# A change to a kernel

A Trainium2 kernel in Tile. Each change is traced through the code before it is run; then its result is given, and at the end why.

## The inputs

From the reference program:

~~~python
D_MODEL = 2048
BATCH = 1
SEQ = 256
DEPTH = 2
N_META = 16
N_MIXERS = 2
N_RWKV = (DEPTH + 1) // 2
N_GLA = DEPTH // 2
D_FF = 4 * D_MODEL
NORM_EPS = 1e-6
RW_HEAD = 64
RW_HEADS = D_MODEL // RW_HEAD
RW_DECAY_LORA = 96
RW_AAA_LORA = 96
RW_MV_LORA = 64
RW_GATE_LORA = 256
RW_GN_EPS = 64e-5
GLA_HEADS = 4
GLA_DK = D_MODEL // 2
GLA_DV = D_MODEL
GLA_HK = GLA_DK // GLA_HEADS
GLA_HV = GLA_DV // GLA_HEADS
GLA_GATE_LORA = 16
GLA_TAU = 16.0
GLA_CHUNK = 64
GLA_HEAD_EPS = 1e-5
GLA_IN = 2 * GLA_DK + 2 * GLA_DV + GLA_GATE_LORA
kernel_name = 'meta_rwkv7_gla_sqrelu_hybrid'
_drawn_inputs = setup_inputs
def setup_inputs(seed: int = 0) -> dict:
    key = jax.random.key(seed)
    ks = iter(jax.random.split(key, 48))
    f32 = jnp.float32
    D = D_MODEL
    def nrm(shape, scale):
        return jax.random.normal(next(ks), shape, f32) * scale
    def unif(shape, lo, hi):
        return jax.random.uniform(next(ks), shape, f32, lo, hi)
    return {
        'x': nrm((BATCH, SEQ, D), 1.0),
        'meta': nrm((N_META, D), 1.0),
        'norm_mix': 1.0 + nrm((DEPTH, D), 0.05),
        'norm_mlp': 1.0 + nrm((DEPTH, D), 0.05),
        'norm_f': 1.0 + nrm((D,), 0.05),
        'mlp_w1': nrm((DEPTH, D, D_FF), D ** -0.5),
        'mlp_w2': nrm((DEPTH, D_FF, D), D_FF ** -0.5),
        'rw_mix': unif((N_RWKV, 6, D), 0.0, 1.0),
        'rw_w_rkv': nrm((N_RWKV, 3, D, D), D ** -0.5),
        'rw_w0': unif((N_RWKV, D), -6.0, -0.5),
        'rw_w1': nrm((N_RWKV, D, RW_DECAY_LORA), D ** -0.5),
        'rw_w2': nrm((N_RWKV, RW_DECAY_LORA, D), 0.5 * RW_DECAY_LORA ** -0.5),
        'rw_a0': nrm((N_RWKV, D), 0.1),
        'rw_a1': nrm((N_RWKV, D, RW_AAA_LORA), D ** -0.5),
        'rw_a2': nrm((N_RWKV, RW_AAA_LORA, D), RW_AAA_LORA ** -0.5),
        'rw_v0': nrm((N_RWKV - 1, D), 0.1),
        'rw_v1': nrm((N_RWKV - 1, D, RW_MV_LORA), D ** -0.5),
        'rw_v2': nrm((N_RWKV - 1, RW_MV_LORA, D), RW_MV_LORA ** -0.5),
        'rw_g1': nrm((N_RWKV, D, RW_GATE_LORA), D ** -0.5),
        'rw_g2': nrm((N_RWKV, RW_GATE_LORA, D), RW_GATE_LORA ** -0.5),
        'rw_k_k': 0.85 + nrm((N_RWKV, D), 0.05),
        'rw_k_a': 1.0 + nrm((N_RWKV, D), 0.05),
        'rw_r_k': nrm((N_RWKV, RW_HEADS, RW_HEAD), 0.1),
        'rw_ln_w': 1.0 + nrm((N_RWKV, D), 0.05),
        'rw_ln_b': nrm((N_RWKV, D), 0.01),
        'rw_w_o': nrm((N_RWKV, D, D), D ** -0.5),
        'gla_w_in': nrm((N_GLA, D, GLA_IN), D ** -0.5),
        'gla_w_a2': nrm((N_GLA, GLA_GATE_LORA, GLA_DK), GLA_GATE_LORA ** -0.5),
        'gla_b_a': nrm((N_GLA, GLA_DK), 0.1),
        'gla_gn_w': 1.0 + nrm((N_GLA, GLA_DV), 0.05),
        'gla_w_o': nrm((N_GLA, GLA_DV, D), GLA_DV ** -0.5),
    }
def setup_inputs(seed=0):
    import zlib
    import numpy as np
    out = dict(_drawn_inputs(seed))
    spreads = {}
    factors = {'rw_w1': 3.741, 'rw_w2': 3.787, 'rw_ln_b': 8.0, 'gla_b_a': 3.003, 'gla_gn_w': 3.212}
    for name, (base, spread) in spreads.items():
        noise = np.random.default_rng([zlib.crc32(name.encode()), seed]).standard_normal(out[name].shape)
        drawn = base * np.exp(spread * noise) if base else spread * noise
        out[name] = __import__('jax').numpy.asarray(drawn.astype(out[name].dtype))
    for name, factor in factors.items():
        out[name] = (out[name] * factor).astype(out[name].dtype)
    return out
~~~

## The kernel

This version passes the check below. Parts that the changes do not touch are left out, as marked.

~~~python
from contextlib import ExitStack
import numpy as np
import concourse.bass as bass
import concourse.tile as tile
from concourse import mybir
from concourse._compat import with_exitstack
F32 = mybir.dt.float32
F32R = mybir.dt.float32r
AF = mybir.ActivationFunctionType
ALU = mybir.AluOpType
AX = mybir.AxisListType
PSUM = bass.MemoryType.PSUM
DRAM = bass.MemoryType.DRAM
P = 128
D = 2048
KT = D // P
NMETA = 16
SEQ = 256
T = NMETA + SEQ
TQ = 320
FF = 4 * D
NHB = FF // D
HEAD = 64
NG = 4
C = 64
NC4 = 4
DECAY = float(np.exp(-0.5))
NORM_EPS = 1e-6
GN_EPS = 64e-5
HK = 256
HV = 512
GH = 4
TAU = 16.0
HEAD_EPS = 1e-5
VEC = ["norm_mix0", "norm_mix1", "norm_mlp0", "norm_mlp1", "norm_f", "mix0", "mix1", "mix2", "mix3",
       "mix4", "mix5", "w0", "a0", "k_k", "k_a", "r_k", "ln_w", "ln_b", "gn_w"]
VI = {n: i for i, n in enumerate(VEC)}
class Kern:
    def __init__(self, ctx, tc, ap):
        self.ctx, self.tc, self.nc, self.ap = ctx, tc, tc.nc, ap
        self.cp = ctx.enter_context(tc.tile_pool(name="cp", bufs=1))
        self.wp = ctx.enter_context(tc.tile_pool(name="wp", bufs=1))
        self.ps = ctx.enter_context(tc.tile_pool(name="ps", bufs=1, space=PSUM))
        self.dp = ctx.enter_context(tc.tile_pool(name="dp", bufs=1, space=DRAM))
        self.uid = 0
        self.hp = ctx.enter_context(tc.tile_pool(name="hp", bufs=1))
        self.xp = ctx.enter_context(tc.tile_pool(name="xp", bufs=1))
        self.hres = self.t(self.hp, [P, KT, T], "hres")
        self.raw_bufs, self.hi_bufs = 3, 2
        self.split_parts = 1
    def nm(self, s):
        self.uid += 1
        return f"{s}_{self.uid}"
    def t(self, pool, shape, tag, bufs=1, dt=F32):
        return pool.tile(shape, dt, tag=tag, bufs=bufs, name=self.nm(tag))
    def xs(self, pool):
        if pool is not self.xp:
            return [self.t(pool, [P, 2, T], "x", KT, F32R) for _ in range(KT)]
        pairs = [self.t(pool, [P, 4, T], "x", KT // 2, F32R) for _ in range(KT // 2)]
        return [p[:, 2 * i : 2 * i + 2] for p in pairs for i in range(2)]
    def pt(self, tag, bufs):
        return self.ps.tile([P, 512], F32, tag=tag, bufs=bufs, name=self.nm(tag))
    def pj(self):
        return self.pt("pj", 2)
    def pm(self):
        return self.pt("pm", 1)
    def ptr(self):
        return self.pt("pt", 2)
    def pry(self):
        return self.pt("pry", 1)
    def pu(self):
        return self.pt("pu", 2)
    def vec(self, name, j):
        c = VI[name] * KT + j
        return self.vecs[:, c : c + 1]
    def consts(self):
# ... lines 77 to 79 left out
        self.ident = self.cst[:, 0:128]
        self.bones = self.cst[:, 128:256]
        self.ones = self.cst[:, 256:384]
        self.maskA = self.cst[:, 384:512]
        self.maskR = self.cst[:64, 512:576]
        self.cent = self.cst[:, 576:704]
        nv = len(VEC) * KT + 8
        self.vecs = self.t(self.cp, [P, nv], "vecs")
        nc.sync.dma_start(self.vecs, ap["vecs"])
        self.b_a = self.vecs[:, len(VEC) * KT :]
        self.omka = self.t(self.cp, [P, KT], "omka")
        c = VI["k_a"] * KT
# ... lines 92 to 96 left out
        for e in (NORM_EPS, GN_EPS, HEAD_EPS):
            x = self.t(self.cp, [P, 1], f"eps{len(self.eps)}")
            nc.vector.memset(x, e)
            self.eps[e] = x
# ... lines 101 to 114 left out
    def mm3(self, out, hi, lo, ws, xh, xl, first, last):
        nc = self.nc
        nc.tensor.matmul(out, hi[:, ws], xh, start=first, stop=False)
        nc.tensor.matmul(out, hi[:, ws], xl, start=False, stop=False)
        nc.tensor.matmul(out, lo[:, ws], xh, start=False, stop=last)
    def proj(self, srcs, x, n, off=0, bank=None):
        ps = bank() if bank else self.pj()
        nk = 8 * len(srcs)
        for i, s in enumerate(srcs):
            hi, lo = self.wload(s)
            for j in range(8):
                kt = 8 * i + j
                xt = x[kt]
                self.mm3(ps[:, :n], hi, lo, slice(j * P, (j + 1) * P), xt[:, 0, off : off + n],
                         xt[:, 1, off : off + n], kt == 0, kt == nk - 1)
        return ps[:, :n]
    def projw(self, srcs, x, off=0):
        nc = self.nc
        ps = self.pj()
        wide = ps.rearrange("p (a t) -> p a t", a=2)
        nk = 8 * len(srcs)
        for i, s in enumerate(srcs):
            hi, lo = self.wload(s)
# ... lines 138 to 143 left out
    def joined(self, pool, halves):
        nc = self.nc
        a, b = halves
        c = self.t(pool, [P, SEQ], "cj", 2)
        nc.scalar.copy(c, b)
        nc.vector.tensor_tensor(out=c, in0=a, in1=c, op=ALU.add)
        return c
    def addto(self, h, halves):
        for a in halves:
            self.nc.vector.tensor_tensor(out=h, in0=a, in1=h, op=ALU.add)
    def proj32(self, srcs, x, n):
        nc = self.nc
        ps = self.pj()
        for i, s in enumerate(srcs):
            with self.tc.high_priority(offset=2000):
                raw = self.t(self.wp, [P, 1024], "raw", self.raw_bufs)
                nc.sync.dma_start(raw, s)
            for j in range(8):
                kt = 8 * i + j
                nc.tensor.matmul(ps[:, :n], raw[:, j * P : (j + 1) * P], x(kt), start=kt == 0, stop=kt == 8 * len(srcs) - 1)
        return ps[:, :n]
    def rstd_from(self, pool, ss, n, scale, eps, tag, bufs=1):
        nc = self.nc
        r = self.t(pool, [P, n], tag, bufs)
        nc.scalar.activation(r, ss, AF.Ln, scale=scale, bias=self.eps[eps])
        nc.scalar.activation(r, r, AF.Exp, scale=-0.5)
        return r
    def prep(self, tmp, kt, h, gname, xt, acc, n):
        nc = self.nc
        g = self.vec(gname, kt)
        nc.scalar.mul(xt[:, 0, :n], h, g)
        nc.vector.scalar_tensor_tensor(out=xt[:, 1, :n], in0=h, scalar=g, in1=xt[:, 0, :n].bitcast(F32),
                                       op0=ALU.mult, op1=ALU.subtract)
        self.sqacc(tmp, kt, h, acc, n)
    def sqacc(self, tmp, kt, h, acc, n, bufs=1):
        nc = self.nc
        if kt == 0:
            nc.scalar.activation(acc[:, :n], h, AF.Square)
        else:
            sq = self.t(tmp, [P, T], "sq", bufs)
            nc.scalar.activation(sq[:, :n], h, AF.Square)
            nc.vector.tensor_tensor(out=acc[:, :n], in0=acc[:, :n], in1=sq[:, :n], op=ALU.add)
    def accstd(self, pool, acc, n, tag="acc", bufs=1):
        ss = self.pm()
        self.nc.tensor.matmul(ss[:, :n], self.ones, acc[:, :n], start=True, stop=True)
        return self.rstd_from(pool, ss[:, :n], n, 1.0 / D, NORM_EPS, tag, bufs)
    def mlp(self, layer, x, rstd, hres, off, done):
# ... lines 191 to 193 left out
        with ExitStack() as es:
            hp = es.enter_context(tc.tile_pool(name=f"hid{layer}", bufs=1, side="right", reuse_waits="tile"))
            def up(b):
                hid = []
                for f in range(KT):
                    src = [w1[b * KT + f, i] for i in range(2)]
                    ps = self.joined(hp, self.projw(src, x)) if n == SEQ else self.proj(src, x, n)
                    z = self.t(hp, [P, T], "z", 2)[:, :n]
                    nc.vector.scalar_tensor_tensor(out=z, in0=ps, scalar=0.0, in1=rstd, op0=ALU.max, op1=ALU.mult)
                    s = self.t(hp, [P, T], "s", 2)[:, :n]
                    nc.scalar.activation(s, z, AF.Square)
                    ht = self.t(hp, [P, 2, T], "h", 2 * KT, F32R)
                    nc.scalar.copy(ht[:, 0, :n], s)
                    nc.vector.tensor_tensor(out=ht[:, 1, :n], in0=s, in1=ht[:, 0, :n].bitcast(F32), op=ALU.subtract)
                    hid.append(ht)
                return hid
            def down(b, hid):
                for f in range(KT):
                    src = [w2[f, 2 * b + i] for i in range(2)]
                    self.addto(hres[:, f, off:], self.projw(src, hid) if n == SEQ else [self.proj(src, hid, n)])
                    if b == NHB - 1:
                        done(f)
# ... lines 216 to 221 left out
    def rwkv(self, done):
        nc, tc, ap = self.nc, self.tc, self.ap
        tt = lambda o, a, b, op=ALU.mult: nc.vector.tensor_tensor(out=o, in0=a, in1=b, op=op)
        hres = self.hres
        outer = ExitStack()
        rp = outer.enter_context(tc.tile_pool(name="rw", bufs=1, reuse_waits="tile"))
        gs = [self.t(rp, [P, T], f"gs{i}") for i in range(2)]
        cad = self.t(self.dp, [KT, P, 2 * T], "cad")
        bkd, ard = (self.t(self.dp, [5, P, KT, 2 * C], n) for n in ("bkd", "ard"))
        rr = [self.t(rp, [P, T], f"r{i}") for i in range(KT)]
        WC = self.t(rp, [P, KT, NC4], "WC")
        early = ExitStack()
        ep = early.enter_context(tc.tile_pool(name="early", bufs=1, side="right", reuse_waits="tile"))
        early2 = ExitStack()
        e2 = early2.enter_context(tc.tile_pool(name="early2", bufs=1, side="right", reuse_waits="tile"))
# ... lines 237 to 247 left out
        for kt in range(0, KT, 2):
            sq = acc if kt == 0 else self.t(ep, [P, 2, T], "bk", 2)
            nc.scalar.activation(sq, d[:, kt : kt + 2], AF.Square)
            if kt:
                tt(acc, acc, sq, ALU.add)
        ss = self.pm()[:, :T]
        for i in range(2):
            nc.tensor.matmul(ss, self.ones, acc[:, i], start=i == 0, stop=i == 1)
        rstd = self.rstd_from(ep, ss, T, 1.0 / D, NORM_EPS, "sq", 2)
        def mixed(o, kt, i):
            nc.vector.scalar_tensor_tensor(out=o, in0=d[:, kt], scalar=self.vec(f"mix{i}", kt), in1=hnp[:, kt, 1:],
                                           op0=ALU.mult, op1=ALU.add)
        def hl(mt, xm):
            nc.scalar.copy(mt[:, 0], xm)
            tt(mt[:, 1], xm, mt[:, 0].bitcast(F32), ALU.subtract)
        def mix1(i, mt, kt):
            xm = self.t(e2, [P, T], "xm", 2)
            mixed(xm, kt, i)
            hl(mt, xm)
        def mix(i, pool):
            out = [self.t(pool, [P, 2, T], "x", KT, F32R) for _ in range(KT)]
            for kt in range(KT):
                mix1(i, out[kt], kt)
            return out
        def mix32(i, pool):
            x = [self.t(pool, [P, 2, T], "x", KT) for _ in range(KT // 2)]
            for kt in range(KT):
                mixed(x[kt // 2][:, kt % 2], kt, i)
            return lambda kt: x[kt // 2][:, kt % 2]
        wr, wk, wv = (ap[f"w_rkv{i}"] for i in range(3))
        lw = ap["lora1"]
        pair = lambda w, f: [w[f, 0], w[f, 1]]
        NR = KT // 2
        om0 = self.t(ep, [P, KT], "om0")
# ... lines 282 to 284 left out
        xr = self.xs(self.xp)
        pss = [f()[:, :T] for f in (self.pj, self.pj, self.ptr, self.ptr, self.pm, self.pu, self.pry, self.pu)]
        for kt in range(KT):
            nc.vector.scalar_tensor_tensor(out=hnp[:, kt, 1:], in0=d[:, kt], scalar=self.vec("norm_mix0", kt),
# ... lines 289 to 299 left out
        for f in range(NR):
            nc.scalar.copy(rr[f], pss[f])
        xw = mix32(1, ep)
        xa = mix32(4, ep)
        tc.keep_in_program_order(nc.scalar.preload_act_table_set("sigmoid_and_others"))
        for f in (NR, NR + 1):
            nc.scalar.copy(rr[f], self.proj(pair(wr, f), xr, T))
        tw = self.t(e2, [P, T], "tw")
        nc.scalar.activation(tw, self.proj32(pair(lw, 0), xw, T), AF.Tanh)
        ta = self.t(e2, [P, T], "ta")
        nc.scalar.copy(ta, self.proj32(pair(lw, 1), xa, T))
        def lora(f):
            l2 = self.t(e2, [96, 2, P], "l2", 2)
            nc.sync.dma_start(l2, ap["lora2"][f])
            st = self.t(ep, [P, 2, T], "ca", 2)
            zw, za = self.pm(), self.pry()
            nc.tensor.matmul(zw[:, :T], l2[:, 0], tw[:96], start=True, stop=True)
            nc.tensor.matmul(za[:, :T], l2[:, 1], ta[:96], start=True, stop=True)
            sg = self.t(ep, [P, T], "iW", 2)
            nc.scalar.activation(sg, zw[:, :T], AF.Sigmoid, bias=self.vec("w0", f))
            nc.scalar.activation(st[:, 1], za[:, :T], AF.Sigmoid, bias=self.vec("a0", f))
            nc.vector.tensor_tensor_scan(out=st[:, 0], data0=m64, data1=sg, initial=0.0, op0=ALU.mult, op1=ALU.add)
            nc.sync.dma_start(cad[f], st.rearrange("p a t -> p (a t)"))
        xg = mix32(5, ep)
        for f in range(NR + 2, KT):
            nc.scalar.copy(rr[f], self.proj(pair(wr, f), xr, T))
            if f == NR + 2:
                for i in range(2):
# ... lines 328 to 331 left out
        tc.keep_in_program_order(nc.scalar.preload_act_table_set("natural_log_exp_and_others"))
        five = lambda x: x[:, :TQ].rearrange("p (c t) -> p c t", c=5)
        bks, ars = ([self.t(ep, [P, 5, 2, C], n, 2) for _ in range(2)] for n in ("bk", "ar"))
        kks, iWs = ([self.t(ep, [P, TQ], n, 2) for _ in range(2)] for n in ("kk", "iW"))
# ... lines 336 to 344 left out
        left = ExitStack()
        slot = lambda tag, n: self.t(self.wp if tag in ("hi", "lo", "raw") else self.xp if tag == "x" else lp, [P, n], tag,
                                     dict(ring=2, hi=2, lo=2, raw=self.raw_bufs, x=KT // 2)[tag])
        order = [(c, g) for g in range(4) for c in range(2)] + [(c, g) for c in (2, 3) for g in range(4)]
        order += [(4, g) for g in range(4)]
        loaded = []
        def uload(c, g):
            t = slot("ring", 1024).rearrange("p (a f n) -> p a f n", a=2, f=4)
            for i, d in enumerate((bkd, ard)):
                nc.sync.dma_start(t[:, i], d[c][:, 4 * g : 4 * g + 4])
            return t
        def more():
            if order:
                loaded.append((uload(*order[0]), *order.pop(0)))
        for f in range(KT):
            r = rr[f]
            bk, ar, kk, iW, kx, Wf = (b[f % 2] for b in (bks, ars, kks, iWs, kxs, Wfs))
            W = Wf[:, 1:]
            ps = self.proj(pair(wk, f), xk, T, bank=self.ptr if f % 2 else None)
            ca = self.t(ep, [P, 2, T], "ca", 2)
            nc.sync.dma_start(ca.rearrange("p a t -> p (a t)"), cad[f])
            sq = self.t(ep, [P, T], "sq", 2)
            nc.scalar.activation(W[:, :T], ca[:, 0], AF.Exp, scale=-DECAY)
            nc.scalar.activation(iW[:, :T], ca[:, 0], AF.Exp, scale=DECAY)
            nc.scalar.mul(kk[:, :T], ps, self.vec("k_k", f))
            nc.scalar.activation(sq, kk[:, :T], AF.Square)
            kn = kx[:, 0, :T]
            nc.scalar.activation(kn, ca[:, 1], AF.Identity, scale=self.vec("k_a", f), bias=self.omka[:, f : f + 1])
            ss = self.pm()[:, :T]
            nc.tensor.matmul(ss, self.bones, sq, start=True, stop=True)
            nc.scalar.activation(sq, ss, AF.Ln, bias=self.tiny)
            nc.scalar.activation(sq, sq, AF.Exp, scale=-0.5)
            tt(kn, ps, kn)
            nc.vector.scalar_tensor_tensor(out=kk[:, :T], in0=sq, scalar=1e12, in1=kk[:, :T], op0=ALU.min, op1=ALU.mult)
            tt(ar[:, :, 0], five(kk), five(Wf))
            nc.scalar.copy(ar[:, :, 0, 0], kk[:, ::C])
            tt(kx[:, 1, :T], kk[:, :T], ca[:, 1])
            tt(bk.rearrange("p c s t -> p s c t"), kx.rearrange("p s (c t) -> p s c t", c=5),
               five(iW).unsqueeze(1).to_broadcast([P, 2, 5, C]))
            nc.sync.dma_start(bkd[:, :, f].rearrange("c p n -> p c n"), bk.rearrange("p c s t -> p c (s t)"))
            tt(ar[:, :4, 1], r[:, : 4 * C].rearrange("p (c t) -> p c t", c=4), W[:, : 4 * C].rearrange("p (c t) -> p c t", c=4))
            tt(ar[:, 4, 1, : T - 4 * C], r[:, 4 * C :], W[:, 4 * C : T])
            nc.sync.dma_start(ard[:, :, f].rearrange("c p n -> p c n"), ar.rearrange("p c s t -> p c (s t)"))
            nc.vector.scalar_tensor_tensor(out=r, in0=r, scalar=self.vec("r_k", f), in1=kn, op0=ALU.mult, op1=ALU.mult)
            nc.scalar.copy(WC[:, f], W[:, C - 1 : 4 * C : C])
            if f == 3:
                xv = self.xs(self.xp)
                for kt in range(KT):
                    mix1(3, xv[kt], kt)
                early2.close()
                lp = left.enter_context(tc.tile_pool(name="rec0", bufs=1, reuse_waits="tile"))
                AMs = [self.t(lp, [P, 32, P], f"AM{c}") for c in range(2)]
                more()
                more()
        early.close()
        rec = ExitStack()
        kp = rec.enter_context(tc.tile_pool(name="rec", bufs=1, side="right", reuse_waits="tile"))
        AMs += [self.t(kp, [P, 32, P], f"AM{c}") for c in range(2, NC4)]
        AMr = self.t(kp, [64, 32, 64], "AMr")
        TA, X, T2 = (self.t(kp, [P, 32, 32], n) for n in ("TA", "X", "T2"))
        X4 = self.t(kp, [64, 16, 32], "X4")
        sb = self.t(kp, [P, KT, HEAD], "S")
        amof = lambda c: AMs[c] if c < NC4 else AMr
        def scores(t, c, g, bank):
            n = C if c < NC4 else 32
            pv = [bank().rearrange("p (h m) -> p h m", h=4)[: 2 * n, :, : 2 * n] for _ in range(2)]
            for p in range(4):
                for q in range(2):
                    rows = slice(64 * q, 64 * q + 64)
                    ar = t[rows, 1, p].rearrange("p (s t) -> p s t", s=2)[:, :, :n]
                    for u in range(2):
                        nc.tensor.matmul(pv[q][n * u : n * u + n, p], t[rows, 0, p, C * u : C * u + n], ar,
                                         start=True, stop=True)
            pe(0.95)
            return lambda: mask(c, g, pv, n)
        def mask(c, g, pv, n):
            mk = self.maskA if c < NC4 else self.maskR
            for q in range(2):
                dve(0.69 if c < NC4 else 0.41)
                tt(amof(c)[:, 8 * g + q : 8 * g + 8 : 2], pv[q], mk.unsqueeze(1).to_broadcast([2 * n, 4, 2 * n]))
        upd = lambda n: self.t(kp, [P, 256], "upd", 1)[:, :n]
        cost = lambda n: 0.155 + 0.00103 * n
        clock = [0.0, 0.0]
        todo = []
        def pe(us):
            clock[0] += us
            fill()
        def dve(us):
            clock[1] = max(clock) + us
        def fill(all=False):
            while todo:
                if todo[0][1] is None:
                    todo[0][1] = next(todo[0][0], "end")
                c = todo[0][1]
                if c == "end":
                    todo.pop(0)
                    continue
                if not all and clock[1] + c > clock[0]:
                    return
                clock[1] = max(clock[1], clock[0] - 2.0) + c
                todo[0][1] = None
        def eliminate(X, n, rows):
            k = rows.stop - rows.start
            x = X[rows]
            for s in range(1, n - 1):
                a, m = n - 1 - s, s
                yield 2 * cost(a * m)
                w = upd(a * m)[rows].rearrange("p (a b) -> p a b", a=a)
                tt(w, x[:, s + 1 : n, s : s + 1].to_broadcast([k, a, m]), x[:, s : s + 1, :m].to_broadcast([k, a, m]))
                tt(x[:, s + 1 : n, :m], x[:, s + 1 : n, :m], w, ALU.add)
        def invert(i):
            bands = [(2 * i + a, b) for a in range(2) for b in range(2)]
            diag = lambda c, u: AMs[c][64 + 32 * u : 96 + 32 * u, :, 32 * u : 32 * u + 32]
            halves = (slice(0, 16), slice(16, 32))
            for b, (c, u) in enumerate(bands):
                nc.scalar.copy(TA[32 * b : 32 * b + 32], diag(c, u))
            for k in halves:
                yield 0.7
                nc.vector.transpose(X[:, k], TA.rearrange("p h t -> p t h")[:, k])
            nc.gpsimd.memset(X.rearrange("p a b -> p (a b)")[:, ::33], 1.0)
            yield from eliminate(X, 32, slice(0, P))
            for k in halves:
                yield 0.7
                nc.vector.transpose(T2.rearrange("p h s -> p s h")[:, k], X.rearrange("p t s -> p s t")[:, k])
            for k in halves:
                yield 0.7
                nc.vector.transpose(TA.rearrange("p h t -> p t h")[:, k], X[:, k])
            for b, (c, u) in enumerate(bands):
                nc.scalar.copy(diag(c, u), TA[32 * b : 32 * b + 32])
            nc.scalar.copy(X[64:96], T2[0:32])
        def invert_short():
            a = AMr[32:64, :, 0:16].rearrange("p h t -> p t h")
            yield 0.7
            nc.vector.transpose(X4[32:64], a)
            nc.gpsimd.memset(X4[32:64].rearrange("p a b -> p (a b)")[:, ::33], 1.0)
            yield from eliminate(X4, 16, slice(32, 64))
            yield 0.7
            nc.vector.transpose(a, X4[32:64])
        def merge1(i, banks):
            for a in range(2):
                am, t11, qs, pq = AMs[2 * i + a], (X, T2)[a], (TA, X)[a], banks[a]()
                for h in range(32):
                    o, k = 32 * (h % 4), 32 * (h // 4)
                    nc.tensor.matmul(pq[o : o + 32, k : k + 32], am[64:96, h, 32:64], t11[64:96, h], start=True, stop=True)
                for j in range(4):
                    nc.scalar.copy(qs[96:128, j::4], pq[32 * j : 32 * j + 32, :256].rearrange("p (h t) -> p h t", h=8))
        def merge2(i, banks):
            for a in range(2):
                am, qs, pq = AMs[2 * i + a], (TA, X)[a], banks[a]()
                for h in range(32):
                    o, k = 32 * (h % 4), 32 * (h // 4)
                    nc.tensor.matmul(pq[o : o + 32, k : k + 32], qs[96:128, h], am[96:128, h, 32:64], start=True, stop=True)
                for j in range(4):
                    nc.scalar.copy(am[64:96, j::4, 32:64], pq[32 * j : 32 * j + 32, :256].rearrange("p (h t) -> p h t", h=8))
        half = lambda x: x.rearrange("p (h v) -> p h v", h=8)
        uvs, ras, bkts, rys, BKz, ARz, pSs = {}, {}, {}, {}, {}, {}, {}
        def geom(c):
            full = c < NC4
            n = C if full else 32
            lo, up = slice(0, n), slice(n, 2 * n)
            return full, n, C if full else T - NC4 * C, amof(c), lo, up, (up, lo)
        def bload(z, c):
            BKz[z] = slot("ring", 1024).rearrange("p (f n) -> p f n", f=8)
            nc.sync.dma_start(BKz[z], bkd[c][:, 8 * z : 8 * z + 8])
        def aload(z, c):
            ARz[z, c] = slot("x", 1024).rearrange("p (f n) -> p f n", f=8)
            nc.sync.dma_start(ARz[z, c], ard[c][:, 8 * z : 8 * z + 8])
        def centre(z, c, tags):
# ... lines 513 to 515 left out
            for i, x in enumerate(uv):
                uvs[z, c + i] = x
            if not full:
                nc.gpsimd.memset(uv[0][: 2 * n], 0.0)
            pvs = [self.ptr() for _ in range(2)]
            for j, pv in enumerate(pvs):
                for p in range(4):
                    nc.tensor.matmul(pv[:w, p * P : p * P + P], hres[:, 8 * z + 4 * j + p, c * C : c * C + w], self.cent,
                                     start=True, stop=True)
            pe(1.95)
            for i, x in enumerate(uv):
                for j, pv in enumerate(pvs):
                    nc.scalar.copy(x[:nr, 8 * j : 8 * j + 8], half(pv[i * C : i * C + nr]))
        def keys(z, c):
            bkts[z] = slot("lo", 1024).rearrange("p (f n) -> p f n", f=8)
            for j in range(2):
                pb = self.ptr()
                for p in range(4):
                    nc.tensor.transpose(pb[:, p * P : p * P + P], BKz[z][:, 4 * j + p], self.ident)
                nc.scalar.copy(bkts[z][:, 4 * j : 4 * j + 4], pb.rearrange("p (f n) -> p f n", f=4))
            pe(1.05)
        def sides(z, c):
            full, n, nr, am, lo, up, at = geom(c)
            ra, uv = ras[z, c], uvs[z, c]
            nc.scalar.mul(uv[up, 0::2], ra[at[0]], -1.0)
            dve(0.65)
            nc.vector.tensor_scalar(out=uv[up, 1::2], in0=ra[at[1]], scalar1=-1.0, scalar2=None, op0=ALU.mult)
        def inner1(z, c, i):
            full, n, nr, am, lo, up, at = geom(c)
            nc.tensor.matmul(ras[z, c][at[i % 2], i // 2], am[:n, 16 * z + i, :n], uvs[z, c][:n, i], start=i < 2,
                             stop=c == 0 and i > 13)
        def inner(z, c):
            ras[z, c] = half(self.pj())
            for i in range(16):
                inner1(z, c, i)
            pe(1.0)
        def state(z, c):
            full, n, nr, am, lo, up, at = geom(c)
            AR, ra = ARz[z, c], ras[z, c]
            ry = rys[z, c] = half((self.pry if z else self.pm)())
            def a_part(p, q):
                rows = slice(64 * q, 64 * q + 64)
                nc.tensor.matmul(ra[at[q], p], AR[rows, p, :n], sb[rows, 8 * z + p], start=False, stop=p == 7)
            def r_part(p, q):
                rows = slice(64 * q, 64 * q + 64)
                nc.tensor.matmul(ry[rows, p, :nr], sb[rows, 8 * z + p], AR[rows, p, C : C + nr], start=p == 0, stop=False)
# ... lines 562 to 565 left out
            else:
                for part in (a_part, r_part):
                    for p in range(8):
                        for q in range(2):
                            part(p, q)
            pe(1.1)
            sides(z, c)
        def solve(z, c):
            full, n, nr, am, lo, up, at = geom(c)
            uv, pu = uvs[z, c], half(self.pu())
            nu = n if full else 16
# ... lines 577 to 579 left out
            for p in range(8):
                for i in (2 * p, 2 * p + 1):
                    o = n * (1 - i % 2)
                    nc.tensor.matmul(pu[o : o + nu, p], am[up, 16 * z + i, :nu], uv[up, i], start=True, stop=True)
                for i in (2 * p, 2 * p + 1) if both else ():
                    inner1(z, c + 1, i)
            pe(1.1)
            nc.scalar.copy(uv[n : n + nu, 0::2], pu[n : n + nu])
            dve(0.65)
            nc.vector.tensor_copy(uv[n : n + nu, 1::2], pu[0:nu])
            if c == 3:
                for i in range(16):
                    inner1(z, 4, i)
                pe(1.0)
        def learn(z, c):
            uv, pS = uvs[z, c], half(self.pu())
            for i in range(16):
                k = slice(64 * (i % 2), 64 * (i % 2) + 64)
                nc.tensor.matmul(pS[k, i // 2], bkts[z][:, i // 2, k], uv[:, i], start=i < 2, stop=i > 13)
            s, w = sb[:, 8 * z : 8 * z + 8], WC[:, 8 * z : 8 * z + 8, c].unsqueeze(2).to_broadcast([P, 8, HEAD])
            pe(1.05)
            if c:
                dve(0.69)
                tt(s, pS, s, ALU.add)
            dve(0.69)
            tt(s, s if c else pS, w)
        def emit(z, c):
            full, n, nr, am, lo, up, at = geom(c)
            uv, ry = uvs[z, c], rys[z, c] if c else half((self.pry if z else self.pm)())
            for i in range(16):
                k = slice(64 * (i % 2), 64 * (i % 2) + 64)
                nc.tensor.matmul(ry[k, i // 2, :nr], uv[: 2 * n, i], am[: 2 * n, 16 * z + i, n : n + nr],
                                 start=c == 0 and i < 2, stop=i > 13)
            pe(1.05)
            nc.scalar.copy(hres[:, 8 * z : 8 * z + 8, c * C : c * C + nr], ry[:, :, :nr])
        gw = lambda f: AMs[0 if f < 15 else 1].rearrange("p a b -> p (a b)")[:, f % 15 * T : f % 15 * T + T]
        g2s = {}
        def gate(f):
            if f % 4 == 0:
                g2s[f // 4] = slot("raw", 1024).rearrange("p (f i n) -> p f i n", f=4, i=2)
                nc.sync.dma_start(g2s[f // 4], ap["g2"][f : f + 4].rearrange("f p i n -> p f i n"))
            pg = self.ptr()[:, :T]
            for i in range(2):
                nc.tensor.matmul(pg, g2s[f // 4][:, f % 4, i], gs[i], start=i == 0, stop=i == 1)
            pe(1.0)
            nc.scalar.copy(gw(f), pg)
        def bonus(f):
            dve(0.5)
            nc.vector.scalar_tensor_tensor(out=rr[f], in0=rr[f], scalar=self.vec("ln_b", f), in1=gw(f), op0=ALU.add,
                                           op1=ALU.mult)
        yo = []
        ys = {}
        def variance(f):
            sq = ys[f] = self.t(kp, [P, T], "ysq", 3)
            nc.scalar.activation(sq, hres[:, f], AF.Square)
            va = self.pm()[:, :T]
            nc.tensor.matmul(va, self.bones, sq, start=True, stop=True)
            nc.scalar.activation(sq, va, AF.Ln, scale=1.0 / HEAD, bias=self.eps[GN_EPS])
            nc.scalar.activation(sq, sq, AF.Exp, scale=-0.5)
        def scaled(f):
            sq = ys[f]
            nc.vector.scalar_tensor_tensor(out=sq, in0=hres[:, f], scalar=self.vec("ln_w", f), in1=sq, op0=ALU.mult,
                                           op1=ALU.mult)
            nc.sync.dma_start(hres[:, f], ap["hT"][:, f])
            tt(sq, sq, gw(f))
            tt(sq, sq, rr[f], ALU.add)
            nc.scalar.copy(yo[f][:, 0], sq)
        def low(f):
            tt(yo[f][:, 1], ys[f], yo[f][:, 0].bitcast(F32), ALU.subtract)
        srcs = [s for f in range(KT) for s in pair(wv, f)] + [ap["rw_oK"][k] for k in range(KT)]
        weights = []
        def ahead():
            if srcs:
                weights.append(self.wload(srcs.pop(0)))
        def v_proj(f):
            ps = self.pj()[:, :T]
            for i in range(2):
                hi, lo = weights.pop(0)
                for j in range(8):
                    if j == 3 and (f, i) != (KT - 1, 1):
                        ahead()
                    kt = 8 * i + j
                    self.mm3(ps, hi, lo, slice(j * P, j * P + P), xv[kt][:, 0], xv[kt][:, 1], kt == 0, kt == KT - 1)
                    yield
            nc.scalar.copy(hres[:, f], ps)
        def unit():
            m = scores(*loaded.pop(0), self.pu if len(order) % 2 else self.ptr)
            more()
            return m
        self.split_parts = 2
        ahead()
        with tc.manual_schedule(engines={mybir.EngineType.PE, mybir.EngineType.DVE}):
            later, when = [], 0
            at, step = dict(), 0
            for f in range(KT):
                for s in (4, 12) if f < 4 else (12,):
                    at[16 * f + s] = f
            mstep = None
            for f in range(KT):
                for _ in v_proj(f):
                    step += 1
                    pe(0.376)
                    if step % 8 == 4 and step < 16 * KT - 4:
                        dve(1.38)
                    for x in [x for x in later if x[0] <= step]:
                        later.remove(x)
                        x[1]()
                    if step in at:
                        later.append((step + 2, unit()))
                        if step % 16 == 12:
                            rk = (self.pry if f % 2 else self.pm)()[:, :T]
                            nc.tensor.matmul(rk, self.bones, rr[f], start=True, stop=True)
                            pe(0.66)
                            later.append((16 * f + 17, lambda f=f, rk=rk: (dve(0.44), tt(rr[f], rk, hres[:, f]))))
                    if step == 64:
                        later.append((68, lambda: todo.append([invert(0), None])))
                    if step > 68 and not todo and mstep is None:
                        mstep = step + 12
                    if step == mstep:
                        merge1(0, (self.ptr, self.ptr))
                        pe(1.4)
                    if mstep and step == mstep + 4:
                        merge2(0, (self.ptr, self.ptr))
                        pe(1.4)
                    if mstep and step == max(mstep + 6, 194):
                        todo.append([invert(1), None])
                    if step == 249:
                        bload(0, 0)
                        centre(0, 0, ("x", "x"))
                    if step == 252:
                        keys(0, 0)
            for x in later:
                x[1]()
            if mstep is None or mstep + 6 >= 16 * KT:
                raise RuntimeError(f"{mstep}")
            print("merge", mstep, clock)
            inner(0, 0)
            sides(0, 0)
            bload(1, 0)
            centre(1, 0, ("x", "x"))
            aload(0, 1)
            aload(1, 1)
            for c in range(5):
                if c:
                    state(0, c)
                    learn(1, c - 1)
                    emit(1, c - 1)
                    if c < 3:
                        aload(1, c + 1)
                if c < 3:
                    bload(0, c + 1)
                solve(0, c)
                if c:
                    state(1, c)
                else:
                    inner(1, 0)
                    sides(1, 0)
                if c < NC4:
                    keys(1, c)
                    learn(0, c)
                emit(0, c)
                solve(1, c)
                if c < 3:
                    bload(1, c + 1)
                    keys(0, c + 1)
                    if c:
                        aload(0, c + 1)
                if c == 0:
                    for z in range(2):
                        centre(z, 2, ("x", "hi"))
                if c == 1:
                    for f in range(8):
                        gate(f)
                    print("B1", clock, len(todo))
                    fill(True)
                    merge1(1, (self.ptr, self.ptr))
                    pe(1.4)
                    gate(8)
                    gate(9)
                    merge2(1, (self.ptr, self.ptr))
                    pe(1.4)
                    todo.append([invert_short(), None])
                if c == 2:
                    for z in range(2):
                        centre(z, 4, ("x",))
                    for f in range(10):
                        bonus(f)
                if c == 3:
                    fill(True)
                    aload(0, 4)
                    aload(1, 4)
            ahead()
            yo += self.xs(self.xp)
            gate(10)
            emit(1, 4)
            variance(0)
            gate(11)
            variance(1)
            gate(12)
            scaled(0)
            variance(2)
            gate(13)
            low(0)
            gate(14)
            gate(15)
            ahead()
            scaled(1)
            NB = 7
            pss = [b()[:, :T] for b in (self.pj, self.pj, self.ptr, self.ptr, self.pu, self.pu, self.pry)]
            for kt in range(KT):
                if kt + 3 < KT:
                    variance(kt + 3)
                if kt + 2 < KT:
                    if kt + 2 > 9:
                        bonus(kt + 2)
                    scaled(kt + 2)
                if kt + 1 < KT:
                    low(kt + 1)
                hi, lo = weights.pop(0)
                for f in range(NB):
                    self.mm3(pss[f], hi, lo, slice(f * P, f * P + P), yo[kt][:, 0], yo[kt][:, 1], kt == 0, kt == KT - 1)
                if kt < KT - 2:
                    ahead()
        rec.close()
        left.close()
        self.split_parts = 1
        for f in range(KT):
            ps = pss[f] if f < NB else self.proj(pair(ap["rw_o"], f), yo, T)
            tt(hres[:, f], ps, hres[:, f], ALU.add)
            done(f)
        outer.close()
    def gla(self, x, rstd, hres, done):
        nc, tc, ap = self.nc, self.tc, self.ap
        tt = lambda o, a, b, op=ALU.mult: nc.vector.tensor_tensor(out=o, in0=a, in1=b, op=op)
        es = ExitStack()
        gp = es.enter_context(tc.tile_pool(name="gla", bufs=1, side="right", reuse_waits="tile"))
        win = ap["gla_in"]
        pair = lambda f: [win[f, 0], win[f, 1]]
        gc = self.t(gp, [P, 832], "gc")
        nc.sync.dma_start(gc, ap["gcst"])
        mG = gc[:, 0:T]
        mk = [gc[:, 272:528], gc[:, 528:784], gc[:16, 784 : 784 + 48]]
        mk2 = self.t(gp, [16, 64], "mk2")
        nc.sync.dma_start(mk2, ap["gmask2"])
# ... lines 824 to 832 left out
        KX = [self.t(gp, [P, 2, ext[i]], f"KX{i}") for i in range(4)]
        for i in range(4):
            nc.gpsimd.memset(KX[i][:, :, NMETA + C * (i + 1) :], 0.0)
        VV = [[self.t(gp, [P, 3, HV], f"V{n}{i}", 1, F32R) for n in "hl"] for i in range(2)]
# ... lines 837 to 839 left out
        A = self.t(gp, [P, 3, 2, SEQ], "A", 1, F32R)
        nc.gpsimd.memset(A[:, 2].bitcast(F32), 0.0)
        def hl(h, l, src):
            nc.scalar.copy(h, src)
            tt(l, src, h.bitcast(F32), ALU.subtract)
        for hd in range(GH):
            Q = self.t(gp, [P, 2, SEQ], "Q", 2)
            pzs = []
            for dt in range(2):
                j = 2 * hd + dt
                pzs.append((self.pry if dt else self.pm)()[:, :T])
                nc.tensor.matmul(pzs[dt], wa2[:, j * P : (j + 1) * P], za, start=True, stop=True)
            for dt in range(2):
                j, pz = 2 * hd + dt, pzs[dt]
# ... lines 854 to 878 left out
                for i in range(4):
                    b0 = NMETA + C * i
                    kx = KX[i][:, dt]
                    cur, prv = slice(b0, b0 + C), slice(max(b0 - C, 0), b0)
                    tt(kx[:, cur], ks[:, cur], enb[:, cur])
                    tt(kx[:, prv], ks[:, prv], dec[:, prv])
                    if i:
                        nc.vector.tensor_scalar(out=kx[:, : prv.start], in0=KX[i - 1][:, dt, : prv.start],
                                                scalar1=eb[:, b0 - 1 : b0], scalar2=None, op0=ALU.mult)
            VH, VL = VV[hd % 2]
            for v in range(4):
# ... lines 890 to 930 left out
            hl(ah[:, 0], ah[:, 1], acc)
            ss = self.pry()
            for i in range(2):
                nc.tensor.matmul(ss[:, :SEQ], onesr, ah[:, i], start=i == 0, stop=i == 1)
# ... lines 935 to 950 left out
        for f in range(KT):
            self.addto(hres[:, f, NMETA:], self.projw([ap["gla_o"][f, i] for i in range(2)], oT))
            done(f)
        es.close()
@with_exitstack
def trunk(ctx, tc, ap):
    K = Kern(ctx, tc, ap)
    nc = tc.nc
    out, hres = ap["out"], K.hres
    st = {}
    def operand(gname, off, pool):
        def f(kt):
            if kt == 0:
                p = pool()
                st["x"] = K.xs(p)
                st["acc"] = K.t(K.sp, [P, T], "acc")
            K.prep(K.sp, kt, hres[:, kt, off:], gname, st["x"][kt], st["acc"], T - off)
        return f
    def x2():
        K.x2p = K.sp = ctx.enter_context(tc.tile_pool(name="x2", bufs=1, side="right", reuse_waits="tile"))
        return K.x2p
    K.rwkv(operand("norm_mlp0", 0, x2))
    rstd = K.accstd(K.sp, st["acc"], T)
    K.mlp(0, st["x"], rstd, hres, 0, operand("norm_mix1", 0, lambda: K.xp))
    rstd = K.accstd(K.sp, st["acc"], T)
    K.gla(st["x"], rstd, hres, operand("norm_mlp1", NMETA, lambda: K.xp))
    rstd = K.accstd(K.sp, st["acc"], SEQ)
    def last(kt):
        if kt == 0:
            st["acc"] = K.t(K.sp, [P, T], "acc")
        h = hres[:, kt, NMETA:]
        K.sqacc(K.sp, kt, h, st["acc"], SEQ)
        nc.scalar.mul(h, h, K.vec("norm_f", kt))
    K.mlp(1, st["x"], rstd, hres, NMETA, last)
    rstd = K.accstd(K.sp, st["acc"], SEQ)
    for a, b in ((0, 2), (2, 5), (5, 8), (8, 11), (11, 14), (14, 16)):
        h = hres[:, a:b, NMETA:]
        nc.vector.tensor_tensor(out=h, in0=h, in1=rstd[:, :SEQ].unsqueeze(1).to_broadcast([P, b - a, SEQ]), op=ALU.mult)
        nc.sync.dma_start(out[:, a:b], h)
def _tiles(w):
    k, f = w.shape
    return np.ascontiguousarray(w.reshape(k // 1024, 8, P, f // P, P).transpose(3, 0, 2, 1, 4)).reshape(
        f // P, k // 1024, P, 1024)
def _pad(w, cols):
    out = np.zeros((w.shape[0], cols), w.dtype)
    out[:, : w.shape[1]] = w
    return out
def _cols(v):
    return v.reshape(-1, P).T
def _consts():
    s, t = np.arange(C)[:, None], np.arange(C)[None, :]
    lt, le = (s < t).astype(np.float32), (s <= t).astype(np.float32)
    blk = lambda a, b: np.block([[a, b], [-a, b]])
    cst = np.zeros((P, 704), np.float32)
    cst[:, 0:128] = np.eye(P)
# ... lines 1006 to 1013 left out
    g[:, :T] = ((tok - NMETA) % C != 0) & (tok != 0)
    caus = (tok[:, None] <= (np.arange(SEQ) + NMETA)[None, :]).astype(np.float32)
    g[:, 272:528] = caus[0:128]
    g[:, 528:784] = caus[128:256]
    return cst, np.ascontiguousarray(m64), g, np.ascontiguousarray(caus[256:272, 192:256])
def kernel(**inputs):
# ... lines 1020 to 1054 left out
    ap = {k: nc.dram_tensor(k + "_d", v.shape, _mybir.dt.from_np(v.dtype), kind="ExternalInput").ap()
          for k, v in arr.items()}
    ap["out"] = nc.dram_tensor("out_d", (P, KT, n), F32, kind="ExternalOutput").ap()
# ... lines 1058 to 1060 left out
    o = r.results[0]["out_d"].transpose(1, 0, 2).reshape(D, n).T
    return np.ascontiguousarray(o)[None]
~~~

## The check

Each version is built for the chip and then run in the instruction-level simulator with its race detector on. The run must end, and the outputs must be finite and agree with the reference within bounds. A version can fail by a data race, a semaphore race, a deadlock, NaN or inf, wrong values, a read of memory that it has not written, or a refusal by the build. The simulator fills memory that was never written with NaN and refuses most reads of bytes that still belong to an earlier tile. Tile gives a tile its slot at its first write; tiles of one tag take their slots in the order in which the code first writes them, while other ready work may be reordered; a deadlock over slots is found when the kernel is built. The race detector takes semaphore waits and drains, with what follows from them, as order. Queue order serves between TensorE's matmuls and transposes, except in the row-tile case below; on another engine it does not order a compute instruction's write after an earlier compute instruction's read, whatever the distance. It also counts as data races, when nothing orders them, two engines on one PSUM bank and 32-partition quadrant, reads included; two matmuls from different row tiles of one tiling mode into one bank and quadrant; and two Pool instructions in which different Q7 cores both read or both write the same 16 partitions, the cores being counted from each operand's start partition. A wait on an engine's compute instruction covers its earlier compute instructions. Most reads of SBUF or PSUM bytes last written under another tensor's name are refused, padding included.

## Change 1, to the kernel above

~~~diff
--- before.py
+++ after.py
@@ -425,7 +425,7 @@
         upd = lambda n: self.t(kp, [P, 256], "upd", 1)[:, :n]
         cost = lambda n: 0.155 + 0.00103 * n
         clock = [0.0, 0.0]
-        todo = []
+        todo, slack = [], [0.6]
         def pe(us):
             clock[0] += us
             fill()
@@ -439,7 +439,7 @@
                 if c == "end":
                     todo.pop(0)
                     continue
-                if not all and clock[1] + c > clock[0]:
+                if not all and clock[1] + c > clock[0] + slack[0]:
                     return
                 clock[1] = max(clock[1], clock[0] - 2.0) + c
                 todo[0][1] = None
@@ -669,12 +669,8 @@
         self.split_parts = 2
         ahead()
         with tc.manual_schedule(engines={mybir.EngineType.PE, mybir.EngineType.DVE}):
-            later, when = [], 0
-            at, step = dict(), 0
-            for f in range(KT):
-                for s in (4, 12) if f < 4 else (12,):
-                    at[16 * f + s] = f
-            mstep = None
+            later, step, mstep = [], 0, None
+            at = [16 * f + s for f in range(KT) for s in ((4, 9, 14) if f < 2 else (4, 12) if f == 2 else (12,) if f > 3 else ())]
             for f in range(KT):
                 for _ in v_proj(f):
                     step += 1
@@ -686,14 +682,14 @@
                         x[1]()
                     if step in at:
                         later.append((step + 2, unit()))
-                        if step % 16 == 12:
-                            rk = (self.pry if f % 2 else self.pm)()[:, :T]
-                            nc.tensor.matmul(rk, self.bones, rr[f], start=True, stop=True)
-                            pe(0.66)
-                            later.append((16 * f + 17, lambda f=f, rk=rk: (dve(0.44), tt(rr[f], rk, hres[:, f]))))
-                    if step == 64:
-                        later.append((68, lambda: todo.append([invert(0), None])))
-                    if step > 68 and not todo and mstep is None:
+                        if step == 44:
+                            later.append((47, lambda: todo.append([invert(0), None])))
+                    if step % 16 == (14 if f < 2 else 12):
+                        rk = (self.pry if f % 2 else self.pm)()[:, :T]
+                        nc.tensor.matmul(rk, self.bones, rr[f], start=True, stop=True)
+                        pe(0.66)
+                        later.append((16 * f + 17, lambda f=f, rk=rk: (dve(0.44), tt(rr[f], rk, hres[:, f]))))
+                    if step > 48 and not todo and mstep is None:
                         mstep = step + 12
                     if step == mstep:
                         merge1(0, (self.ptr, self.ptr))
@@ -701,7 +697,7 @@
                     if mstep and step == mstep + 4:
                         merge2(0, (self.ptr, self.ptr))
                         pe(1.4)
-                    if mstep and step == max(mstep + 6, 194):
+                    if mstep and step == mstep + 6:
                         todo.append([invert(1), None])
                     if step == 249:
                         bload(0, 0)
@@ -713,6 +709,7 @@
             if mstep is None or mstep + 6 >= 16 * KT:
                 raise RuntimeError(f"{mstep}")
             print("merge", mstep, clock)
+            slack[0] = 0.25
             inner(0, 0)
             sides(0, 0)
             bload(1, 0)
~~~

### Trace

1. The diff, hunk by hunk.
 - `slack` is added; `fill` admits work while `clock[1] + c <= clock[0] + slack[0]`, at 0.6.
 - `at` becomes a list: 4, 9, 14 in f 0 and 1; 4, 12 in f 2; none in f 3; 12 from f 4. `when` and the dict go.
 - `invert(0)` is queued at 47 rather than 68; the `rk` matmul moves out of the unit branch, to step%16 == 14 for f<2, else 12 (banks `pm`/`pry`).
 - The `mstep` test opens after 48; `invert(1)` is queued at `mstep + 6`, without the floor of 194.
 - `slack[0] = 0.25` after the loop.

2. Do the units still match `order`? Old: 2·4+12 = 20. New: 3+3+2+0+12 = 20, equal to 8+8+4 entries. Units 0..7 (c 0 and 1) run at 4, 9, 14, 20, 25, 30, 36, 44. Units 8..19 run at 76, 92, ..., 252. Unit 8 is (2,0) at 76, unit 11 is (2,3) at 124, unit 15 is (3,3) at 188. The count agrees.

3. Does `rk` lose its closure value or its data? `lambda f=f, rk=rk` binds both. Its consumer is at 16f+17, after the generator resumes and emits `nc.scalar.copy(hres[:, f], ps)`. Banks alternate by f, and each is read by 16f+17 before f+2 takes it. Closed.

4. Score banks: `pu` or `ptr`, two each, with the mask two steps later. Spacing is at least five steps, so a unit's mask is emitted before the next unit. The last two both take `ptr`, at 236 and 252, 16 steps apart. `centre` at 249 uses `ptr` too, after the mask at 238. Closed.

5. Is `invert(0)` early? Unit 7, (1,3), is scored at 44 and its mask is emitted at 46. The lambda queues `invert(0)` at 47; the next `pe` is in step 48. Its first `next` emits the `TA` copies after all eight masks. This one is in order.

6. Is `invert(1)` early? It reads `diag(c, u)` of AMs[2] and AMs[3], all 32 heads. The last writer is `mask(3, 3)`, emitted in step 190 by `later`, after that step's `pe`. The old floor of 194 kept the read behind it; now only `mstep` decides, so `mstep` must be computed.

7. The model: let d = clock[1] − clock[0]. `pe(x)` lowers d by x, then admits costs while d+c ≤ 0.6. `dve(u)` makes d = max(d,0)+u. Costs of `invert(0)`: 0.7 twice; thirty of 0.31+0.00206·s(31−s); 0.7 four times. Call the middle ones e1..e30. Fixed events: 0.376 per step; `dve(1.38)` at steps 4 and 12 of each 16; rr 0.44 at step 1; from f 4, unit 0.95 and rk 0.66 at 12, mask 1.38 at 14.

8. First trips. The mask at 46 leaves d = 1.38, so 48 has 0.628. After the 0.44 at 49, step 52 stands at −0.436 and takes the first 0.7 (0.264), then `dve` makes 1.644. Step 57 takes the second; 58 e1; 59 e2 (d 0.513). At 60 e3 would reach 0.620 and is refused; `dve` and rk leave 0.857. Step 62 takes e3, 64 e4, 65 e5, 68 e6, 74 e7, 75 e8 (0.595), 77 e9. At 78 d is −0.045, e10 is refused, and the mask sets 1.38.

9. Middle trips.
 - f 5: e10 at 84, e11 at 89, e12 at 91 (−0.1822+0.7797 = 0.5975, admitted), e13 at 93.
 - f 6: e14 at 100, e15 at 106, e16 at 108, e17 at 109.
 - f 7: e18 at 116, e19 at 122, e20 at 124; e21 is refused at 125 (0.6024) and taken at 126. The state after 126 is the same either way.
 - f 8: e22 at 132, e23 at 138; e24 is refused at 139 (0.6014) and taken at 140, again the same state either way; e25 at 141, e26 at 142, then the mask gives 1.820.

10. Last trips.
 - f 9: 148 stands at 0.004 and takes e27; 153 e28, 154 e29, 155 e30 (d 0.569). At 156 `dve`, unit and rk leave −0.037; 0.7 would reach 0.663, refused. Step 157 takes the first closing 0.7. At 158 0.611 is refused, and the mask sets 1.38.
 - f 10: 161 has 0.252, plus 0.44 gives 0.692. Step 164 stands at −0.436 and takes the second, then `dve` gives 1.644. Step 169 stands at −0.236 and takes the third (0.464). Step 170 at 0.088 refuses. Step 171 at −0.288 takes the fourth, and the next `next` returns "end", so `todo` empties.
 Hence `mstep = 171 + 12 = 183`.

11. With `mstep` 183: merge1 at 183, merge2 at 187, and `todo.append([invert(1), None])` at the end of step 189. Step 190 begins with `pe(0.376)`, so `fill` calls `next(todo[0][0], "end")` before any cost test. That emits `nc.scalar.copy(TA[32 * b : 32 * b + 32], diag(c, u))` for four bands. Only afterwards does `for x in [x for x in later if x[0] <= step]` run the mask of unit 15, scored at 188.

12. What the copies read: for c = 3, rows 64..127 and heads 0..31 of AM3. `mask(3, 3)` writes heads 24..31 through `8 * g + q : 8 * g + 8 : 2`, and no other earlier instruction writes them. AM3 is a `kp` tile whose only earlier writers are the masks of g 0..2 (units 12..14). Could Tile restore the order? Dependencies follow emission, so the mask is a write after this read and is made to wait for the copy. The bytes hold either nothing or a tile of the closed `early` pools.

13. Remaining places. `merge1(0)` and `merge2(0)` take `ptr`; the neighbouring unit at 188 is odd, so it takes `pu`, and the mask at 174 has freed both earlier `ptr` tiles of unit 14. The guard `mstep + 6 >= 256` does not fire at 189. Slack 0.25 afterwards only shifts DVE emission of `invert(1)` and `invert_short`; `fill(True)` drains both before merge1(1) and before chunk 4's solve. No new operand form appears.

14. Ranking: the early read in step 12 comes from build-time emission order, so it is present on every schedule, although it hangs on one step (finish at 171 rather than 172). The clocks depend only on printed lines. The forecast is that the simulator stops at the ScalarE copy of AM3's diagonal, on heads 24..31 not yet written by their mask.

Verdict before the run: it reads memory that it has not written, or goes out of bounds (chance of passing: 6 in 100).

### Result

The version read memory that it had not written, or went out of bounds.

~~~text
RuntimeError: Attempt to read data for sbuf tensor AM3_532_3184 (id: 449) accessed memory that's potentially conflicting with
  - x_184_1128 (line 55, id: 170)
  - x_185_1129 (line 55, id: 171)
~~~

## Trying a fix

Steps 6, 11 and 12 found this. AM3_532_3184 is AMs[3]; the refused read is its diagonal copy into TA, ahead of mask(3, 3). x_184_1128 and x_185_1129 are likely the earlier tiles on heads 24..31. The queueing of invert(1) needs a floor at step 190.

~~~diff
--- before.py
+++ after.py
@@ -698,5 +698,5 @@
                         merge2(0, (self.ptr, self.ptr))
                         pe(1.4)
-                    if mstep and step == mstep + 6:
+                    if mstep and step == max(mstep + 6, 190):
                         todo.append([invert(1), None])
                     if step == 249:
~~~

Step 190 emits the mask of unit 15 through later before its own test queues invert(1), so the copies come from pe in step 191 at the earliest, whatever mstep is. Merge2 at 187 still precedes them, and fill(True) still drains the generator. invert(0) at 47 already follows the mask at 46. The floor adds no tile or bank use. What remains is a fault in the shifted units or slack that the stop hid. Chance of passing: 88 in 100.

The patched version passed the check.

The pass confirms that holding `invert(1)` back to step 190 is enough for every read to find written bytes; it shows neither `mstep` nor which copy was refused, and the patched version was not run on a chip. The patch cures the fault: the mask of unit 15 is now emitted before the copies. By the trace's count it gives up one step of early queueing, 190 for 189; the rest of the change stays. The code shows no other place to mend.

## Why change 1 failed

The rule comes from the check's text: most reads of bytes that still belong to an earlier tile are refused, as the copy's is here, so the last mask must be emitted before the copies that read it. Before the change the modelled clock protected them: with `invert(0)` queued at 68 and no slack, its work cannot end by step 176, so `mstep + 6` lay past 194 without the floor.

A chip would be harmed: by the code the inverse would be formed from leftover bytes in eight heads, and its write-back would later replace the diagonal that the mask had written.

The trace in hindsight. Steps 11 and 12 decided it: the queueing at 189 and `pe` ahead of the `later` loop in 190. The failing run settles that AM3 is read before those bytes are its own. Neither run shows `mstep`; the code has a `print` of it, but no output is shown, so 183 rests on the trace's clock arithmetic. A value of 184 would have been safe, since the first copies would then follow the mask of 190.

Step 12 left open "either nothing or a tile of the closed `early` pools"; the message shows earlier tiles, of tag `x`. Step 6 is wrong that the old floor of 194 kept the read behind the mask: in the first kernel the clock alone put `mstep + 6` past 194. The forecast does not rest on that. The patched version passed, so no second fault lay behind this one under the check.

To carry over. When a change lets a modelled clock decide when a reader's code is emitted, compute the earliest step it can reach and compare it with the step that emits the last write of those bytes, including the order of calls within one step. A constant floor such as 194 may not bind before the change and yet be the only thing that would hold that order after it.
